# A change to a kernel

A Trainium2 kernel in raw Bass. Each change is traced through the code before it is run; then its result is given, and at the end why.

## The inputs

From the reference program:

~~~python
D_MODEL = 1024
BATCH = 1
SEQ = 1024
DEPTH = 2
N_META = 16
A_HEADS = 8
HEAD_DIM = 64
A_WIDTH = A_HEADS * HEAD_DIM
KV_RANK = 256
IDX_HEADS = 4
IDX_DIM = 64
TOPK_MAX = 256
Q_BLOCK = 128
ROPE_THETA = 500000.0
ROT_DIM = HEAD_DIM // 4
B_HEADS = 8
B_HEAD_DIM = 64
B_WIDTH = B_HEADS * B_HEAD_DIM
DECAY_LORA = 64
AAA_LORA = 64
MV_LORA = 32
GATE_LORA = 160
GN_EPS = 64e-5
FFN_HIDDEN = 4 * D_MODEL
NORM_EPS = 1e-6
A_COLS = A_WIDTH + KV_RANK + IDX_HEADS * IDX_DIM + IDX_DIM + IDX_HEADS
B_COLS = 3 * B_WIDTH + DECAY_LORA + AAA_LORA + GATE_LORA
IN_COLS = A_COLS + B_COLS
kernel_name = "hymba_dsa_rwkv7_hybrid_trunk"
~~~

The reference program's inputs, by name, type and shape:

~~~text
x: float32 [1, 1024, 1024]
meta_tokens: float32 [16, 1024]
norm_mix_pre: float32 [2, 1024]
norm_mix_post: float32 [2, 1024]
norm_ffn_pre: float32 [2, 1024]
norm_ffn_post: float32 [2, 1024]
w_in: float32 [2, 1024, 2916]
mu_shift: float32 [2, 1824]
kv_norm: float32 [2, 256]
w_uk: float32 [2, 256, 64]
w_uv: float32 [2, 256, 64]
idx_k_norm_g: float32 [2, 64]
idx_k_norm_b: float32 [2, 64]
time_w0: float32 [2, 512]
time_w2: float32 [2, 64, 512]
time_a0: float32 [2, 512]
time_a2: float32 [2, 64, 512]
time_g2: float32 [2, 160, 512]
time_k_k: float32 [2, 512]
time_k_a: float32 [2, 512]
time_r_k: float32 [2, 512]
ln_x_w: float32 [2, 512]
ln_x_b: float32 [2, 512]
w_in_vmix: float32 [1, 1024, 32]
mu_vmix: float32 [1, 32]
time_v0: float32 [1, 512]
time_v2: float32 [1, 32, 512]
w_o: float32 [2, 1024, 1024]
w_up: float32 [2, 1024, 4096]
w_down: float32 [2, 4096, 1024]
~~~

## The kernel

This version passes the check below. Parts that the changes do not touch are left out, as marked.

~~~python
from contextlib import ExitStack, contextmanager
import numpy as np
import concourse.bass as bass
from concourse import mybir
F32 = mybir.dt.float32
I32 = mybir.dt.int32
U8 = mybir.dt.uint8
ALU = mybir.AluOpType
ACT = mybir.ActivationFunctionType
P = 128
D = 1024
KT = D // P
SEQ, META = 1024, 16
T = SEQ + META
DEPTH = 2
SLICES, SW = 3, 348
W = SLICES * SW
CH = 64
NCH = -(-T // CH)
ZW = NCH * CH
HEAD = 64
TOPK = 256
KV = 256
FFN = 4 * D
MT_FFN = FFN // P
QB = 128
NQB = -(-T // QB)
FIRST_SEL = TOPK // QB
NSEL = NQB - FIRST_SEL
# ... lines 30 to 32 left out
NORM_EPS, GN_EPS = 1e-6, 64e-5
DECAY = float(np.exp(-0.5))
LEVELS = 6
# ... lines 36 to 42 stand in the diff
PCOL, NP_ = {}, 0
for _name, _n in PARAMS.items():
    PCOL[_name] = NP_
    NP_ += _n
CONSTS = dict(ident=P, ones=P, blockmean=P, rot=P, causal=P, strict=P, inv0=P, inv0t=P,
              levels=(LEVELS - 1) * P, incl=CH, nincl=CH, reset=ZW, shifts=31, eps=2)
# ... lines 49 to 57 left out
ARENA = KT * W + MT_FFN * W
U0, Z0 = 0, KT * W
SC0 = Z0 + NZ * ZW
SEL_W = [min(P * (b + 1), T) for b in range(NQB)]
SC_AT = [sum(SEL_W[FIRST_SEL:b]) for b in range(NQB)]
TAIL0 = SC0 + sum(SEL_W[FIRST_SEL:])
HID0 = KT * W
# ... lines 65 to 70 left out
H0 = MIX0 + KT * W
# ... lines 72 to 94 left out
def constants():
# ... lines 96 to 126 left out
    cos, sin = np.ones((P, W), np.float32), np.zeros((P, W), np.float32)
# ... lines 128 to 131 left out
class Tally:
    def __init__(self, eng, sems, **credit):
        self.eng, self.sems, self.n, self.i, self.per = eng, sems, dict(credit), None, {}
    def value(self, name, more=0):
        n = self.n[name] + more
        return self.i * self.per.get(name, 0) + n if self.i is not None and self.per.get(name, 0) else n
    def next(self, name, more=1):
        self.n[name] = self.n.get(name, 0) + more
        return self.value(name)
    def skip(self, name, more):
        self.n[name] = self.n.get(name, 0) + more
# ... lines 143 to 155 left out
def trunk(nc, h_in, units, small, params, consts, rope, out):
    with ExitStack() as ctx:
        def sb(name, cols, dt=F32):
            return ctx.enter_context(nc.sbuf_tensor(name, [P, cols], dt))
        arena = sb("arena", ARENA)
# ... lines 161 to 168 left out
        ps = ctx.enter_context(nc.psum_tensor("ps", [P, 8, 512], F32))
        h_dram = nc.dram_tensor("h_scratch", (KT, P, W), F32, kind="Internal").ap()
        att_dram = nc.dram_tensor("att_scratch", (P, 4, W), F32, kind="Internal").ap()
        v_dram = nc.dram_tensor("vfirst_scratch", (4, P, T), F32, kind="Internal").ap()
        names = (
            "dve_done", "act_done",
            "consts_in", "small_in", "h_loaded", "h_stored", "v_stored", "v_in", "att_stored", "att_in",
# ... lines 176 to 182 stand in the diff
            "pt_ready", "pt_out", "pv_ready", "osb_ready", "att_out", "mask_ready", "mask_spread", "attn_done", "z_all",
            "lora_in", "lora_ready", "lora_out", "kk_in", "kk_ready", "kk_out", "kk_sq",
            "rwkv_in", "scan_ready", "exp_ready", "bd_ready", "pairs_ready", "km_out", "m_ready", "mt_ready", "x_ready", "x_out",
            "mx_ready", "w_ready", "w_out", "u_mm", "u_out", "s_ready", "s_out", "y_out", "rwkv_done",
            "post_in", "post_ready", "vmix_ready")
        S = {n: ctx.enter_context(nc.semaphore(n)) for n in names}
        landed = [ctx.enter_context(nc.semaphore(f"unit_landed{k}")) for k in range(RING)]
        block = ctx.enter_context(nc.Block())
        def tile(base, k=0, n=W, stride=W):
            return arena[:, base + k * stride:base + k * stride + n]
        def four(base, n, stride=ZW):
            return arena[:, base:base + 4 * stride].rearrange("p (g n) -> p g n", n=stride)[:, :, 0:n]
        def z(j, n=W):
            return tile(Z0, j, n, ZW)
        def thirds(ap):
            return ap.rearrange("p (s n) -> p s n", s=SLICES)
        def banks(b):
            return ps[:, b:b + SLICES, 0:SW]
        def const(name):
            return cst[:, CCOL[name]:CCOL[name] + CONSTS[name]]
        def par(l, name, j=0, n=1):
            c = l * NP_ + PCOL[name] + j
            return prm[:, c:c + n]
        def ax(name, a=0, n=None):
            return aux[:, ACOL[name] + a:ACOL[name] + a + (n or AUX[name] - a)]
# ... lines 208 to 216 left out
        ident = const("ident")
        eps_norm, eps_gn = const("eps")[:, 0:1], const("eps")[:, 1:2]
        stage = arena[:, TAIL0:TAIL0 + 1 + W]
        rstd = arena[:, TAIL0:TAIL0 + W]
        junk = [arena[:, TAIL0 + 1048 + 264 * j:TAIL0 + 1048 + 264 * (j + 1)].bitcast(U8) for j in range(3)]
        mask01 = arena[:, TAIL0:TAIL0 + 2 * P]
        h_at = lambda k: tile(H0, k)
        mix_at = lambda k: tile(MIX0, k)
# ... lines 225 to 230 stand in the diff
        pt = [arena[:, PT0 + j * NQB * P:PT0 + (j + 1) * NQB * P].rearrange("p (b q) -> p b q", q=P)
              for j in range(2)]
        osb = arena[:, OSB0:OSB0 + 4 * P]
        att_t = arena[:, ATT0:ATT0 + 4 * P].rearrange("p (g q) -> p g q", g=4)
        flat = ps[:, :, :].rearrange("p b n -> p (b n)")
        relu = [arena[:, Z0 + NZA * ZW + 512 * j:Z0 + NZA * ZW + 512 * (j + 1)] for j in range(4)]
        yv = lambda g, n=W: tile(X_Y0, g, n, ZW)
        def sc(b):
            a = SC0 + SC_AT[b]
            return arena[:, a:a + SEL_W[b]]
        def rows(b):
            return min(QB, T - b * QB)
        def slice_(s):
            return slice(s * SW, (s + 1) * SW)
        logits = [(b, k0, min(512, SEL_W[b] - k0), h) for b in range(FIRST_SEL, NQB)
                  for k0 in range(0, SEL_W[b], 512) for h in range(4)]
# ... lines 247 to 252 stand in the diff
        @block.sync
        def _(sp):
            for k in range(RING):
                sp.dma_start(ring[:, k * D:(k + 1) * D], units[k]).then_inc(landed[k], 16)
            with sp.Fori(1, DEPTH * UNITS // RING) as i:
                for k in range(RING):
                    sp.wait_ge(S["unit_done"], i * RING + (k + 1 - RING))
                    sp.dma_start(ring[:, k * D:(k + 1) * D],
                                 units[bass.ds(i * RING + k, 1)].rearrange("a p n -> (a p) n")).then_inc(landed[k], 16)
        @block.gpsimd
        def _(pool):
            w = Tally(pool, S)
            def dma(o, i, name):
                nc.gpsimd.dma_start(o, i).then_inc(S[name], 16)
            dma(cst[:, :], consts, "consts_in")
            dma(prm[:, :], params, "consts_in")
            for k in range(KT):
# ... lines 270 to 281 stand in the diff
                        dma(v_dram[g], z(Z_V + g, T), "v_stored")
                for b in range(NQB):
                    n = rows(b)
                    if b == packed - 1:
                        pool.wait_ge(S["mask_ready"], w.next("mask_ready"))
                        r = rows(packed)
                        for h in range(1, 8):
                            a = SC0 + SC_AT[packed]
                            dma(arena[h * r:(h + 1) * r, a:a + T], sc(packed)[0:r], "mask_spread")
                    pool.wait_ge(S["att_out"], w.next("att_out"))
                    dma(att_dram[:, :, b * QB:b * QB + n], att_t[:, :, 0:n], "att_stored")
                if l:
                    pool.wait_ge(S["attn_done"], w.next("attn_done"))
                    for g in range(4):
                        dma(tile(X_KK0, g, T, ZW), v_dram[g], "v_in")
                pool.wait_ge(S["att_stored"], w.next("att_stored", 16 * NQB))
                pool.wait_ge(S["rwkv_done"], w.next("rwkv_done"))
                dma(four(X_A0, T), att_dram[:, :, 0:T], "att_in")
                if l == 0:
                    pool.wait_ge(S["v_stored"], w.next("v_stored", 64))
# ... lines 302 to 323 stand in the diff
                    for j in range(tiles_in):
                        pe.wait_ge(S["tile_out"], w.next("tile_out"))
                        b = SLICES * (j % 2)
                        for g in range(group):
# ... lines 328 to 344 stand in the diff
                pe.wait_ge(S[wait], w.next(wait))
                for s in range(SLICES):
                    ins = mm(ps[:, b + s, 0:SW], lhs, src[:, slice_(s)], start=True, stop=True)
                ins.then_inc(S[done], 1)
            def rotate(srcs):
                for j, src in enumerate(srcs):
                    one(const("rot"), src, SLICES * (j % 2), "rot_in", "rot_ready")
            def pe_chunk(w, odd):
# ... lines 353 to 402 left out
                for half in range(2):
                    pe.wait_ge(S["u_out"], w.next("u_out"))
                    for g in pairs(half):
# ... lines 406 to 410 left out
                        ins = mm(y, u_[:, g], lb[:, g], start=False, stop=True)
# ... lines 412 to 416 left out
                    pe_chunk(w, 1)
                pe_chunk(w, 0)
            pe.wait_ge(S["consts_in"], 32)
# ... lines 420 to 433 stand in the diff
                                              ident[64:68, 64:68])
                ins.then_inc(S["wi_ready"], 1)
                pe.wait_ge(S["idx_in"], w.next("idx_in"))
                for j, (b, k0, kn, h) in enumerate(logits):
                    pe.wait_ge(S["relu_ready"], w.next("relu_ready"))
                    r, n = HEAD * (h % 2), rows(b)
                    mm(ps[0:n, j % 4, 0:kn], z(Z_QI + h // 2)[r:r + HEAD, b * QB:b * QB + n],
                       z(Z_KI)[r:r + HEAD, k0:k0 + kn], start=True, stop=True).then_inc(S["logit_ready"], 1)
                pe.wait_ge(S["relu_ready"], w.value("relu_ready", 4))
                project(NZ - NZA, lambda k: tile(U0, k), base + NZA)
                pe.wait_ge(S["tile_out"], w.value("tile_out", 2))
# ... lines 445 to 509 left out
                pe.wait_ge(S["pt_out"], w.value("pt_out", 2))
# ... lines 511 to 527 left out
                pe.wait_ge(S["lora_out"], w.value("lora_out", 2))
# ... lines 529 to 533 left out
                for g in range(4):
                    c = slice(g * P, (g + 1) * P)
                    one(const("blockmean"), yv(g), 0, "post_in", "post_ready")
                    one(const("blockmean"), tile(X_S0, 0), SLICES, "post_in", "var_ready")
                    one(const("blockmean"), tile(X_S0, 2), 0, "post_in", "post_ready")
                    for s in range(SLICES):
                        mm(ps[:, 3 + s, 0:SW], ax("g2a")[:, c], z(Z_XG)[:, slice_(s)], start=True, stop=False)
                        ins = mm(ps[:, 3 + s, 0:SW], ax("g2b")[0:32, c], z(Z_MISC)[0:32, slice_(s)],
                                 start=False, stop=True)
                    ins.then_inc(S["post_ready"], 1)
# ... lines 544 to 556 stand in the diff
            go = nc.scalar.activation
            nc.scalar.sem_inc(S["tile_out"], 2)
            nc.scalar.sem_inc(S["relu_ready"], 4)
            nc.scalar.sem_inc(S["pt_out"], 2)
            nc.scalar.sem_inc(S["lora_out"], 2)
# ... lines 562 to 573 stand in the diff
                        act.wait_ge(S["unit_done"], w.next("unit_done", group))
                        go(thirds(dst(i * 2 + j)), banks(SLICES * j), func).then_inc(S["tile_out"], 1)
                        w.skip("tile_out", 1)
            def z_copies(count):
                with w.loop(count // 2, unit_done=2, tile_out=2, z_ready=2):
                    for j in range(2):
                        act.wait_ge(S["unit_done"], w.next("unit_done"))
                        act.wait_ge(S["z_ready"], w.next("z_ready"))
                        go(thirds(stage[:, 1:1 + W]), banks(SLICES * j), ACT.Copy).then_inc(S["tile_out"], 1)
                        w.skip("tile_out", 1)
            def act_factors(w, i, odd):
                cs = four(X_S0, ZW)[:, :, bass.ds(i * CH, CH)]
                go(cb4("ep%d" % odd, CH + 1)[:, :, 1:], cs, ACT.Exp, scale=-DECAY)
                go(cb4("en", CH), cs, ACT.Exp, scale=DECAY).then_inc(S["exp_ready"], 1)
            def act_chunk(w, i, odd, last=False):
# ... lines 589 to 591 left out
                go(cb4("bm"), bank4(5), ACT.Copy, scale=-1.0).then_inc(S["km_out"], 1)
# ... lines 593 to 600 left out
                for ready, dst, b, done in (("w_ready", "x", (0, 1), "w_out"), ("u_mm", "u", (2, 5), "u_out")):
                    for half in range(2):
                        act.wait_ge(S[ready], w.next(ready))
                        go(cb(dst, 512)[:, 256 * half:256 * (half + 1)], ps[:, b[half], 0:256],
                           ACT.Copy).then_inc(S[done], 1)
                act.wait_ge(S["s_ready"], w.next("s_ready", 2))
                go(four(X_Y0, ZW)[:, :, bass.ds(i * CH, CH)], bank4(3, CH), ACT.Copy).then_inc(S["y_out"], 1)
            act.wait_ge(S["consts_in"], 32)
# ... lines 609 to 622 stand in the diff
                    go(relu[j % 4][0:rows(b), 0:kn], ps[0:rows(b), j % 4, 0:kn], ACT.Relu).then_inc(S["relu_ready"], 1)
                z_copies(NZ - NZA)
                act.wait_ge(S["kv_ready"], w.next("kv_ready"))
                go(thirds(key), banks(0), ACT.Copy).then_inc(S["act_done"], 1)
                go(val[:, 0:8, :], ps[:, 3, :].rearrange("p (b d) -> p b d", d=HEAD), ACT.Copy)\
                    .then_inc(S["act_done"], 1)
                go(val[0:rows(8), 8, :], ps[0:rows(8), 4, 0:HEAD], ACT.Copy).then_inc(S["kv_out"], 1)
                w.skip("act_done", 2)
                turned = 0
                for u in range(len(jobs) + 3):
                    if u < len(jobs):
# ... lines 634 to 637 left out
                        go(sm[u % 3][0:n, 0:SEL_W[b]], sm[u % 3][0:n, 0:SEL_W[b]], ACT.Exp, scale=-1.0,
                           bias=stat[0:n, 16 + u % 3:17 + u % 3],
                           accum_out=stat[0:n, c:c + 1]).then_inc(S["prob_ready"], 1)
# ... lines 641 to 651 left out
                    if u >= 3 and jobs[u - 3][1] == 7:
                        b = jobs[u - 3][0]
                        act.wait_ge(S["pt_ready"], w.next("pt_ready"))
                        if b or l:
                            act.wait_ge(S["att_stored"], 16 * (l * NQB + b))
                        if b == packed:
                            n = rows(b)
                            heads = ps[:, 5 + turned % 2, 0:P].rearrange("p (g r q) -> p g r q", r=2, q=n)
                            go(att_t[0:HEAD, :, 0:n], heads[0:HEAD, :, 0], ACT.Copy).then_inc(S["act_done"], 1)
                            w.skip("act_done", 1)
                            go(att_t[HEAD:P, :, 0:n], heads[HEAD:P, :, 1], ACT.Copy).then_inc(S["pt_out"], 1)
                        else:
                            go(att_t, bank4(5 + turned % 2), ACT.Copy).then_inc(S["pt_out"], 1)
                        w.skip("pt_out", 1)
                        act.wait_ge(S["act_done"], w.value("act_done"))
                        act.wait_ge(S["pt_out"], w.value("pt_out"))
                        act.sem_inc(S["att_out"], 1)
                        turned += 1
                act.wait_ge(S["attn_done"], w.next("attn_done"))
                go(z(Z_LORA)[0:64], z(Z_LORA)[0:64], ACT.Tanh).then_inc(S["act_done"], 1)
                act.wait_ge(S["act_done"], w.next("act_done"))
                go(z(Z_XG), z(Z_XG), ACT.Sigmoid).then_inc(S["act_done"], 1)
                act.wait_ge(S["act_done"], w.next("act_done"))
                go(z(Z_MISC)[0:32], z(Z_MISC)[0:32], ACT.Sigmoid).then_inc(S["act_done"], 1)
                act.wait_ge(S["act_done"], w.next("act_done"))
                act.sem_inc(S["lora_in"], 1)
                outs = [(dst, name, g) for g in range(4) for dst, name in ((X_S0, "w0"), (X_A0, "a0"))]
                outs += [(X_Y0, "v0", g) for g in range(4)] if l else []
                for j, (dst, name, g) in enumerate(outs):
                    act.wait_ge(S["lora_ready"], w.next("lora_ready"))
                    go(thirds(tile(dst, g, W, ZW)), banks(SLICES * (j % 2)), ACT.Sigmoid,
                       bias=par(l, name, g), scale=1.0).then_inc(S["lora_out"], 1)
                    w.skip("lora_out", 1)
                act.wait_ge(S["kk_sq"], w.next("kk_sq"))
                go(four(X_Y0, W), four(X_Y0, W), ACT.Sqrt).then_inc(S["root_ready"], 1)
# ... lines 687 to 693 left out
                for g in range(4):
                    act.wait_ge(S["var_ready"], w.next("var_ready"))
# ... lines 696 to 711 stand in the diff
            for name, n in (("z_ready", 1), ("sq_used", 2), ("relu_used", 4), ("kk_out", 2),
                            ("s_out", 2)):
                nc.vector.sem_inc(S[name], n)
            w = Tally(dve, S, tile_out=2, relu_ready=4, z_ready=1, s_out=2, y_out=1)
# ... lines 716 to 726 stand in the diff
                do(v.tensor_tensor(dst, stage[:, 0:W], stage[:, 1:1 + W], ALU.subtract))
                v.scalar_tensor_tensor(dst, dst, prm[:, bass.ds(j + (l * NP_ + PCOL["mu"]), 1)],
                                              stage[:, 1:1 + W], ALU.mult, ALU.add).then_inc(S["z_ready"], 1)
                dve.wait_ge(S["z_ready"], w.next("z_ready"))
            def ropes(tiles_, tmp):
                dve.sem_inc(S["rot_in"], 1)
                for j, x in enumerate(tiles_):
                    if j + 1 < len(tiles_):
                        dve.sem_inc(S["rot_in"], 1)
                    dve.wait_ge(S["rot_ready"], w.next("rot_ready"))
                    do(v.tensor_tensor(thirds(tmp), banks(SLICES * (j % 2)), thirds(ax("sin")), ALU.mult))
                    do(v.tensor_tensor(x, x, ax("cos"), ALU.mult))
# ... lines 739 to 780 stand in the diff
                t, above, left = (a[0:n, j:j + 1] for a in (best, count, trial))
                if step == 0:
                    do(v.tensor_scalar(eq, x, t, None, ALU.is_equal))
                if step == 1:
                    do(v.tensor_scalar(x, x, t, None, ALU.is_gt, ALU.add, accum_out=above))
                if step == 2:
                    do(v.tensor_scalar(left, above, -1.0, float(TOPK), ALU.mult, ALU.add))
                if step == 3:
                    do(v.tensor_tensor_scan(pre, eq, eq, 0.0, ALU.add, ALU.max))
                if step == 4:
                    do(v.scalar_tensor_tensor(eq, pre, left, eq, ALU.is_le, ALU.mult))
                if step == 5:
                    do(v.tensor_tensor(x, x, eq, ALU.add))
                if step == 6:
                    do(v.tensor_scalar(x, x, -NEG, NEG, ALU.mult, ALU.add))
# ... lines 796 to 810 left out
            def dve_chunk(w, i, odd, last=False):
# ... lines 812 to 815 left out
                for half in range(2):
                    m, mt, off, abt = (half2(n, half) for n in ("m", "mt", "off", "abt"))
                    if half == 0:
                        v.tensor_tensor(cb4("abt"), bank4(0), over4(const("strict")), ALU.mult)\
                            .then_inc(S["dve_done"], 1)
                        abt_done = w.next("dve_done")
                    v.tensor_tensor(m, bank4(1)[:, 2 * half:2 * half + 2], over2(const("inv0")), ALU.mult)\
                        .then_inc(S["dve_done"], 1)
                    m_done = w.next("dve_done")
                    dve.wait_ge(S["dve_done"], abt_done)
                    v.tensor_tensor(off, abt, level[0], ALU.mult)
                    dve.wait_ge(S["dve_done"], m_done)
                    v.tensor_tensor(m, m, over2(ident), ALU.add).then_inc(S["m_ready"], 1)
                    do(v.tensor_tensor(mt, abt, over2(const("inv0t")), ALU.mult))
                    v.tensor_tensor(mt, mt, over2(ident), ALU.add).then_inc(S["mt_ready"], 1)
# ... lines 831 to 847 left out
                for half in range(2):
                    s_ = half2("s", half)
                    dve.wait_ge(S["s_ready"], w.next("s_ready"))
                    do(v.tensor_tensor(s_, s_, bank2(4, 7, half), ALU.add))
                    grown = cb4("ep%d" % odd, CH + 1)[:, 2 * half:2 * half + 2, CH:CH + 1].broadcast_to([P, 2, P])
                    v.tensor_tensor(s_, s_, grown, ALU.mult).then_inc(S["s_out"], 1)
# ... lines 854 to 880 stand in the diff
                dve.sem_inc(S["idx_in"], 1)
                for j, (b, k0, kn, h) in enumerate(logits):
                    n = rows(b)
                    dve.wait_ge(S["relu_ready"], w.next("relu_ready"))
                    o, r, c = sc(b)[0:n, k0:k0 + kn], relu[j % 4][0:n, 0:kn], wi[0:n, 4 * b + h:4 * b + h + 1]
                    if h == 0:
                        ins = v.tensor_scalar(o, r, c, None, ALU.mult)
                    else:
# ... lines 889 to 894 stand in the diff
                    do(v.tensor_tensor(d, d, const("causal")[0:n, 0:n], ALU.add))
                do(v.memset(stage[:, 0:1], 0.0))
                first_step()
# ... lines 898 to 907 stand in the diff
                do(v.tensor_copy(mask01[:, P:2 * P], const("causal")))
                do(v.memset(qx, 0.0))
                for r in (0, 1):
                    do(v.tensor_copy(qx.rearrange("p (g r q) -> p g r q", g=4, r=2)[HEAD * r:HEAD * (r + 1), :, r],
                                     four(Z0 + Z_Q * ZW, ZW)[HEAD * r:HEAD * (r + 1), :, packed * QB:T]))
                dve.sem_inc(S["attn_in"], 1)
                for u in range(len(jobs) + 2):
                    if u < len(jobs):
                        b, h = jobs[u]
                        n, k = jrows(b), SEL_W[b]
                        mask = mask01[0:n, (2 - 1 - b) * P:2 * P] if b < FIRST_SEL else sc(b)[0:n]
                        if b == packed:
                            dve.wait_ge(S["mask_spread"], w.next("mask_spread", 16 * 7))
                        dve.wait_ge(S["score_ready"], w.next("score_ready"))
                        c = (u % 2) * SLICES * 512
# ... lines 923 to 938 stand in the diff
                        b = jobs[u - 2][0]
                        dve.wait_ge(S["pv_ready"], w.next("pv_ready"))
                        if b == packed:
                            sums = stat[:, 8 * (b % 2):8 * (b % 2) + 1]
                            do(v.reciprocal(sums, sums))
                            v.tensor_scalar(osb[:, 0:P].rearrange("p (r d) -> p r d", r=2),
                                            ps[:, 7, 0:HEAD].unsqueeze(1).broadcast_to([P, 2, HEAD]), sums, None,
# ... lines 946 to 953 left out
                dve.wait_ge(S["att_stored"], 16 * (l + 1) * NQB)
                dve.sem_inc(S["attn_done"], 1)
# ... lines 956 to 964 left out
                dve.wait_ge(S["att_stored"], 16 * NQB * (l + 1))
                do(v.memset(four(X_S0, ZW)[:, :, W:ZW], 0.0))
                do(v.memset(four(X_A0, ZW)[:, :, W:ZW], 0.0))
                for g in range(4):
# ... lines 969 to 971 left out
                    dve.sem_inc(S["kk_in"], 1)
# ... lines 973 to 976 left out
                for g in range(4):
                    dve.wait_ge(S["kk_ready"], w.next("kk_ready"))
                    v.tensor_scalar(thirds(yv(g)), banks(SLICES * (g % 2)), float(HEAD), 1e-24, ALU.mult, ALU.max).then_inc(S["dve_done"], 1)
                    dve.wait_ge(S["dve_done"], w.next("dve_done"))
                    dve.sem_inc(S["kk_out"], 1)
                dve.sem_inc(S["kk_sq"], 1)
                dve.wait_ge(S["root_ready"], w.next("root_ready"))
# ... lines 984 to 995 left out
                dve.sem_inc(S["scan_ready"], 1)
                dve.sem_inc(S["rwkv_in"], 1)
# ... lines 998 to 1004 left out
                dve.wait_ge(S["y_out"], w.value("y_out"))
                dve.sem_inc(S["rwkv_done"], 1)
                dve.sem_inc(S["post_in"], 1)
                for g in range(4):
# ... lines 1009 to 1012 left out
                    dve.sem_inc(S["post_in"], 1)
                    do(v.scalar_tensor_tensor(t2, z(Z_R + g), par(l, "rk", g), z(Z_K + g), ALU.mult, ALU.mult))
                    dve.wait_ge(S["root_ready"], w.next("root_ready"))
                    dve.sem_inc(S["post_in"], 1)
                    do(v.reciprocal(t1, t1))
                    do(v.scalar_tensor_tensor(y, y, par(l, "lnw", g), t1, ALU.mult, ALU.mult))
                    dve.wait_ge(S["post_ready"], w.next("post_ready"))
                    do(v.scalar_tensor_tensor(thirds(t1), banks(0), float(HEAD), thirds(z(Z_V + g)), ALU.mult, ALU.mult))
                    do(v.scalar_tensor_tensor(y, y, par(l, "lnb", g), t1, ALU.add, ALU.add))
                    dve.wait_ge(S["post_ready"], w.next("post_ready"))
                    if g < 3:
                        dve.sem_inc(S["post_in"], 1)
                    do(v.tensor_tensor(thirds(y), thirds(y), banks(SLICES), ALU.mult))
# ... lines 1026 to 1050 stand in the diff
    from concourse import mybir as _mybir
    from concourse.bass_utils import run_bass_kernel_spmd as _run
    f = {k: _np.asarray(v) for k, v in inputs.items()}
    zeros = lambda *s: _np.zeros(s, _np.float32)
    h = _np.concatenate([f["meta_tokens"], f["x"][0], zeros(W - T, D)], axis=0).T.reshape(KT, P, W)
    def blocks(w):
        k, m = w.shape
        return w.reshape(k // D, KT, P, m // P, P).transpose(3, 0, 2, 1, 4).reshape(-1, P, D)
    def columns(l):
        w = f["w_in"][l]
        q, c, qi, ki, wi_, r, k, v, xw, xa, xg = _np.split(
# ... lines 1062 to 1087 left out
    consts, rope = constants()
# ... lines 1089 to 1099 left out
~~~

## The check

Each version is built for the chip and then run in the instruction-level simulator with its race detector on. The run must end, and the outputs must be finite and agree with the reference within bounds. A version can fail by a data race, a semaphore race, a deadlock, NaN or inf, wrong values, a read of memory that it has not written, or a refusal by the build. The simulator fills memory that was never written with NaN and refuses most reads of bytes that still belong to an earlier tile.

## Change 1, to the kernel above

~~~diff
--- before.py
+++ after.py
@@ -36,7 +36,7 @@
 Z_MISC, Z_KI, Z_QI, Z_C, Z_Q, Z_R, Z_K, Z_V, Z_LORA, Z_XG = 0, 1, 2, 4, 6, 10, 14, 18, 22, 23
 NZ = 24
 NZA = 12
-BITS_Z = 4
+BITS_Z = 3
 UNITS = NZ + KT + MT_FFN + KT * (FFN // D)
 PARAMS = dict(mix_pre=8, mix_post=8, ffn_pre=8, ffn_post=8, mu=NZ, kvn=2, ig=1, ib=1,
               w0=4, a0=4, kk=4, ka=4, rk=4, lnw=4, lnb=4, v0=4)
@@ -176,7 +176,7 @@
             "out_stored",
             "unit_done",
             "tile_out", "z_ready",
-            "sq_ready", "sq_used", "root_ready", "u_ready", "h_ready", "mix_ready", "hid_ready", "down_out",
+            "sq_ready", "sq_used", "root_ready", "u_ready", "h_ready", "mix_ready", "hid_ready",
             "rot_in", "rot_ready", "var_ready", "wi_ready", "wi_out", "c_ready",
             "idx_in", "logit_ready", "relu_ready", "relu_used",
             "kv_ready", "kv_out", "attn_in", "score_ready", "sm_ready", "prob_ready",
@@ -225,6 +225,8 @@
         f_at = lambda k: tile(U0, k)
         sq_at = [tile(SQ0, j) for j in range(2)]
         zsq = [z(22), z(23)]
+        sq_sum, sq_one = ax("cos", 0, W), ax("cos", W, W)
+        res_at = lambda k: tile(HID0, k)
         key = tile(KEY0)
         val = arena[:, VAL0:VAL0 + NQB * HEAD].rearrange("p (b d) -> p b d", d=HEAD)
         sm = [tile(SM0, j) for j in range(3)]
@@ -247,6 +249,7 @@
         assert 8 * rows(NQB - 1) == P
         packed = NQB - 1
         jobs = [(b, h) for b in range(packed) for h in range(8)] + [(packed, 7)]
+        selected = range(FIRST_SEL, NQB)
         jrows = lambda b: P if b == packed else QB
         qx = arena[:, QX0:QX0 + P]
         turns = lambda b: [(k0, min(4, b + 1 - k0)) for k0 in range(0, b + 1, 4)]
@@ -270,12 +273,12 @@
                 dma(h_at(k), h_in[k], "h_loaded")
             for l in range(DEPTH):
                 dma(ax("w2a2", 0, NA_ - 2 * W), small[l], "small_in")
-                dma(ax("cos", 0, 2 * W), rope, "small_in")
                 if l:
-                    pool.wait_ge(S["h_ready"], w.next("h_ready"))
                     for k in range(KT):
+                        pool.wait_ge(S["h_ready"], w.next("h_ready"))
                         dma(h_dram[k], h_at(k), "h_stored")
                     pool.wait_ge(S["h_stored"], w.next("h_stored", 16 * KT))
+                dma(ax("cos", 0, 2 * W), rope, "small_in")
                 pool.wait_ge(S["z_all"], w.next("z_all"))
                 if l == 0:
                     for g in range(4):
@@ -302,22 +305,22 @@
                 pool.wait_ge(S["mix_ready"], w.next("mix_ready"))
                 for k in range(KT):
                     dma(h_at(k), h_dram[k] if l else h_in[k], "h_loaded")
-                pool.wait_ge(S["h_ready"], w.next("h_ready"))
                 for k in range(KT):
+                    pool.wait_ge(S["h_ready"], w.next("h_ready"))
                     dma(h_dram[k], h_at(k), "h_stored")
                 pool.wait_ge(S["h_stored"], w.next("h_stored", 16 * KT))
-                pool.wait_ge(S["down_out"], w.next("down_out"))
+                pool.wait_ge(S["unit_done"], (l + 1) * UNITS - (FFN // D - 1))
                 for k in range(KT):
-                    dma(h_at(k), h_dram[k], "h_loaded")
-            pool.wait_ge(S["h_ready"], w.next("h_ready"))
+                    dma(res_at(k), h_dram[k], "h_loaded")
             for k in range(KT):
+                pool.wait_ge(S["h_ready"], w.next("h_ready"))
                 dma(out[k], h_at(k), "out_stored")
             pool.wait_ge(S["out_stored"], w.next("out_stored", 16 * KT))
         @block.tensor
         def _(pe):
             w = Tally(pe, S)
             mm = nc.tensor.matmul
-            def project(count, rhs, first, group=1):
+            def project(count, rhs, first, group=1, ready=None):
                 tiles_in = max(2, RING // group)
                 visits = tiles_in * group // RING
                 with w.loop(count // tiles_in, tile_out=tiles_in) as i:
@@ -328,17 +331,19 @@
                             u = j * group + g
                             pe.wait_ge(landed[u % RING], i * (16 * visits) + 16 * ((first + u) // RING + 1))
                             for k in range(KT):
+                                if ready is not None:
+                                    pe.wait_ge(S["u_ready"], ready + k + 1)
                                 for s in range(SLICES):
                                     ins = mm(ps[:, b + s, 0:SW],
                                              ring[:, (u % RING) * D + k * P:(u % RING) * D + (k + 1) * P],
                                              rhs(g * KT + k)[:, slice_(s)],
                                              start=(g == 0 and k == 0), stop=(g == group - 1 and k == KT - 1))
                             ins.then_inc(S["unit_done"], 1)
-            def norm_sums(count, sq):
+            def norm_sums(count, sq, b=0):
                 for k in range(count):
                     pe.wait_ge(S["sq_ready"], w.next("sq_ready"))
                     for s in range(SLICES):
-                        ins = mm(ps[:, s, 0:SW], const("ones"), sq[k % 2][:, slice_(s)],
+                        ins = mm(ps[:, b + s, 0:SW], const("ones"), sq[k % 2][:, slice_(s)],
                                  start=(k == 0), stop=(k == count - 1))
                     ins.then_inc(S["sq_used"], 1)
             def one(lhs, src, b, wait, done):
@@ -420,14 +425,13 @@
             for l in range(DEPTH):
                 base = l * UNITS
                 norm_sums(KT, sq_at)
-                pe.wait_ge(S["u_ready"], w.next("u_ready"))
-                project(NZA, lambda k: tile(U0, k), base)
+                project(NZA, lambda k: tile(U0, k), base, ready=2 * KT * l)
                 pe.wait_ge(S["small_in"], 32 * (l + 1))
                 pe.wait_ge(S["tile_out"], w.value("tile_out", 2))
-                norm_sums(2, zsq)
                 one(const("blockmean"), z(Z_KI), 0, "rot_in", "rot_ready")
-                one(const("blockmean"), z(20), SLICES, "rot_in", "var_ready")
-                rotate([z(Z_KI), z(Z_QI), z(Z_QI + 1)])
+                norm_sums(2, zsq, SLICES)
+                one(const("blockmean"), z(20), 0, "rot_in", "var_ready")
+                rotate([z(Z_QI), z(Z_QI + 1), z(Z_KI)])
                 for b in range(NQB):
                     n = rows(b)
                     ins = nc.tensor.transpose(ps[0:n, 6, 4 * b:4 * b + 4], z(Z_MISC)[64:68, b * QB:b * QB + n],
@@ -544,13 +548,12 @@
                 pe.wait_ge(S["mix_ready"], w.next("mix_ready"))
                 pe.wait_ge(S["att_in"], 16 * (l + 1))
                 project(KT, lambda k: tile(X_A0, k, W, ZW) if k < 4 else yv(k - 4), base + NZ)
+                norm_sums(1, [sq_sum])
                 norm_sums(KT, sq_at)
-                norm_sums(KT, sq_at)
-                pe.wait_ge(S["u_ready"], w.next("u_ready"))
-                project(MT_FFN, lambda k: tile(U0, k), base + NZ + KT)
+                project(MT_FFN, lambda k: tile(U0, k), base + NZ + KT, ready=2 * KT * l + KT)
                 pe.wait_ge(S["hid_ready"], w.next("hid_ready"))
                 project(KT, lambda k: tile(HID0, k), base + NZ + KT + MT_FFN, group=FFN // D)
-                norm_sums(KT, sq_at)
+                norm_sums(1, [sq_sum])
         @block.scalar
         def _(act):
             w = Tally(act, S)
@@ -562,12 +565,16 @@
             nc.scalar.sem_inc(S["y_out"], 1)
             for name, n in (("tile_out", 2), ("relu_ready", 4), ("pt_out", 2), ("lora_out", 2)):
                 w.skip(name, n)
-            def squares(count, src, sq, n):
+            def root(n, b=0):
+                act.wait_ge(S["sq_used"], w.value("sq_used", 2))
+                go(thirds(rstd), banks(b), ACT.Sqrt, bias=eps_norm, scale=1.0 / n).then_inc(S["root_ready"], 1)
+            def squares(count, src, sq, n, b=0, ready=False):
                 for k in range(count):
+                    if ready:
+                        act.wait_ge(S["h_ready"], w.next("h_ready"))
                     act.wait_ge(S["sq_used"], w.next("sq_used"))
                     go(sq[k % 2], src(k), ACT.Square).then_inc(S["sq_ready"], 1)
-                act.wait_ge(S["sq_used"], w.value("sq_used", 2))
-                go(thirds(rstd), banks(0), ACT.Sqrt, bias=eps_norm, scale=1.0 / n).then_inc(S["root_ready"], 1)
+                root(n, b)
             def copies(count, dst, func=ACT.Copy, group=1):
                 with w.loop(count // 2, unit_done=2 * group, tile_out=2) as i:
                     for j in range(2):
@@ -609,14 +616,12 @@
             for l in range(DEPTH):
                 if l == 0:
                     act.wait_ge(S["h_loaded"], w.next("h_loaded", 16 * KT))
-                else:
-                    act.wait_ge(S["h_ready"], w.next("h_ready"))
-                squares(KT, h_at, sq_at, D)
+                squares(KT, h_at, sq_at, D, ready=l > 0)
                 z_copies(NZA)
                 act.wait_ge(S["z_ready"], w.value("z_ready", 1))
-                squares(2, lambda k: z(Z_C + k), zsq, KV)
+                squares(2, lambda k: z(Z_C + k), zsq, KV, SLICES)
                 act.wait_ge(S["var_ready"], w.next("var_ready"))
-                go(thirds(z(21)), banks(SLICES), ACT.Sqrt, bias=eps_norm, scale=1.0).then_inc(S["root_ready"], 1)
+                go(thirds(z(21)), banks(0), ACT.Sqrt, bias=eps_norm, scale=1.0).then_inc(S["root_ready"], 1)
                 for j, (b, k0, kn, h) in enumerate(logits):
                     act.wait_ge(S["logit_ready"], w.next("logit_ready"))
                     act.wait_ge(S["relu_used"], w.next("relu_used"))
@@ -696,16 +701,17 @@
                     go(thirds(tile(X_S0, 1)), banks(SLICES), ACT.Sqrt, bias=eps_gn, scale=1.0)\
                         .then_inc(S["root_ready"], 1)
                 copies(KT, lambda k: arena[:, bass.ds(k * W + MIX0, W)])
-                act.wait_ge(S["tile_out"], w.value("tile_out"))
-                squares(KT, mix_at, sq_at, D)
-                act.wait_ge(S["h_ready"], w.next("h_ready"))
-                squares(KT, h_at, sq_at, D)
+                w.skip("sq_used", 1)
+                root(D)
+                squares(KT, h_at, sq_at, D, ready=True)
+                early = MT_FFN // 2
+                assert HID0 + early * W <= H0
+                copies(early, lambda k: arena[:, bass.ds(k * W + HID0, W)], ACT.Relu)
                 act.wait_ge(S["h_stored"], w.next("h_stored", 16 * KT * (1 if l == 0 else 2)))
-                copies(MT_FFN, lambda k: arena[:, bass.ds(k * W + HID0, W)], ACT.Relu)
+                copies(MT_FFN - early, lambda k: arena[:, bass.ds(k * W + (HID0 + early * W), W)], ACT.Relu)
                 copies(KT, lambda k: arena[:, bass.ds(k * W + U0, W)], group=FFN // D)
-                act.wait_ge(S["tile_out"], w.value("tile_out"))
-                act.sem_inc(S["down_out"], 1)
-                squares(KT, f_at, sq_at, D)
+                w.skip("sq_used", 1)
+                root(D)
         @block.vector
         def _(dve):
             v = nc.vector
@@ -716,11 +722,37 @@
             def do(ins):
                 ins.then_inc(S["dve_done"], 1)
                 dve.wait_ge(S["dve_done"], w.next("dve_done"))
-            def scale_all(l, count, src, dst, gain, root=None):
+            def normed(l, gain):
                 dve.wait_ge(S["root_ready"], w.next("root_ready"))
                 do(v.reciprocal(rstd, rstd))
-                for k in range(count):
-                    do(v.scalar_tensor_tensor(dst(k), src(k), par(l, gain, k), rstd, ALU.mult, ALU.mult))
+                for k in range(KT):
+                    v.scalar_tensor_tensor(tile(U0, k), h_at(k), par(l, gain, k), rstd, ALU.mult, ALU.mult)\
+                        .then_inc(S["u_ready"], 1)
+                w.skip("u_ready", KT)
+                dve.wait_ge(S["u_ready"], w.value("u_ready"))
+            def sum_squares(src):
+                for k in range(KT):
+                    dve.wait_ge(S["tile_out"], w.next("tile_out"))
+                    do(v.tensor_tensor(sq_one if k else sq_sum, src(k), src(k), ALU.mult))
+                    if k:
+                        do(v.tensor_tensor(sq_sum, sq_sum, sq_one, ALU.add))
+                dve.sem_inc(S["sq_ready"], 1)
+            def add_normed(l, src, gain, res):
+                dve.wait_ge(S["root_ready"], w.next("root_ready"))
+                do(v.reciprocal(rstd, rstd))
+                scaled = []
+                for k in range(KT + 1):
+                    if k < KT:
+                        v.scalar_tensor_tensor(src(k), src(k), par(l, gain, k), rstd, ALU.mult, ALU.mult)\
+                            .then_inc(S["dve_done"], 1)
+                        scaled.append(w.next("dve_done"))
+                    if k == 0:
+                        dve.wait_ge(S["h_loaded"], res_loaded)
+                    else:
+                        dve.wait_ge(S["dve_done"], scaled[k - 1])
+                        v.tensor_tensor(h_at(k - 1), res(k - 1), src(k - 1), ALU.add).then_inc(S["h_ready"], 1)
+                w.skip("h_ready", KT)
+                dve.wait_ge(S["h_ready"], w.value("h_ready"))
             def z_tile(l, j):
                 dve.wait_ge(S["tile_out"], w.next("tile_out"))
                 dst = arena[:, bass.ds(j * ZW + Z0, W)]
@@ -739,42 +771,46 @@
                     do(v.tensor_tensor(x, x, tmp, ALU.add))
             count, pos, best, cand, trial, acc, one_ = (sel[:, j * NSEL:(j + 1) * NSEL] for j in range(7))
             best_i, cand_i, acc_i, trial_i, ones_i = (a.bitcast(I32) for a in (best, cand, acc, trial, one_))
-            def count_ge():
+            def count_ge(blocks):
                 done = []
-                for b in range(FIRST_SEL, NQB):
-                    j, n = b - FIRST_SEL, rows(b)
+                for j, b in enumerate(blocks):
+                    n, c = rows(b), slice(b - FIRST_SEL, b - FIRST_SEL + 1)
                     if j >= len(junk):
                         dve.wait_ge(S["dve_done"], done[j - len(junk)])
-                    v.tensor_scalar(junk[j % 3][0:n, 0:SEL_W[b]], sc(b)[0:n], trial[0:n, j:j + 1], None,
-                                    ALU.is_ge, ALU.add, accum_out=count[0:n, j:j + 1]).then_inc(S["dve_done"], 1)
+                    v.tensor_scalar(junk[j % 3][0:n, 0:SEL_W[b]], sc(b)[0:n], trial[0:n, c], None,
+                                    ALU.is_ge, ALU.add, accum_out=count[0:n, c]).then_inc(S["dve_done"], 1)
                     done.append(w.next("dve_done"))
                 dve.wait_ge(S["dve_done"], done[-1])
             def first_step():
                 do(v.memset(sel[:, :], 0.0))
-                count_ge()
+                count_ge(selected)
                 do(v.tensor_scalar(pos, count, float(TOPK), None, ALU.is_ge))
                 do(v.tensor_scalar(acc_i, count, float(TOPK), None, ALU.is_lt))
                 do(v.tensor_scalar(best_i, acc_i, 31, None, ALU.logical_shift_left))
                 do(v.tensor_scalar(ones_i, pos, 0.0, 1.0, ALU.mult, ALU.add))
                 do(v.memset(count[:, NSEL - 1:NSEL], float(T)))
-            def bit_step(bit):
+            def bit_step(bit, blocks):
+                c = slice(blocks[0] - FIRST_SEL, blocks[-1] - FIRST_SEL + 1)
                 shift = const("shifts").bitcast(I32)[:, bass.ds(bit, 1)]
-                do(v.scalar_tensor_tensor(trial_i, ones_i, shift, best_i, ALU.logical_shift_left, ALU.bitwise_or))
-                count_ge()
-                do(v.scalar_tensor_tensor(acc_i, count, float(TOPK), pos, ALU.is_ge, ALU.is_equal))
-                do(v.scalar_tensor_tensor(best_i, acc_i, shift, best_i, ALU.logical_shift_left, ALU.bitwise_or))
-            def last_step():
-                lo, hi = count.bitcast(I32), trial.bitcast(I32)
-                do(v.tensor_scalar(lo, best_i, 0xFFFF, None, ALU.bitwise_and))
-                do(v.tensor_scalar(hi, best_i, 16, None, ALU.logical_shift_right))
+                do(v.scalar_tensor_tensor(trial_i[:, c], ones_i[:, c], shift, best_i[:, c],
+                                          ALU.logical_shift_left, ALU.bitwise_or))
+                count_ge(blocks)
+                do(v.scalar_tensor_tensor(acc_i[:, c], count[:, c], float(TOPK), pos[:, c], ALU.is_ge, ALU.is_equal))
+                do(v.scalar_tensor_tensor(best_i[:, c], acc_i[:, c], shift, best_i[:, c],
+                                          ALU.logical_shift_left, ALU.bitwise_or))
+            def last_step(b):
+                c = slice(b - FIRST_SEL, b - FIRST_SEL + 1)
+                lo, hi, up, under, found = (a[:, c] for a in (count.bitcast(I32), trial_i, cand_i, acc_i, best_i))
+                do(v.tensor_scalar(lo, found, 0xFFFF, None, ALU.bitwise_and))
+                do(v.tensor_scalar(hi, found, 16, None, ALU.logical_shift_right))
                 do(v.tensor_scalar(lo, lo, 1.0, None, ALU.add))
-                do(v.tensor_scalar(cand_i, lo, 16, None, ALU.logical_shift_right))
-                do(v.tensor_tensor(hi, hi, cand_i, ALU.add))
+                do(v.tensor_scalar(up, lo, 16, None, ALU.logical_shift_right))
+                do(v.tensor_tensor(hi, hi, up, ALU.add))
                 do(v.tensor_scalar(lo, lo, 0xFFFF, None, ALU.bitwise_and))
                 do(v.tensor_scalar(hi, hi, 16, None, ALU.logical_shift_left))
-                do(v.tensor_tensor(cand_i, hi, lo, ALU.bitwise_or))
-                do(v.tensor_scalar(acc_i, pos, 0.5, None, ALU.is_lt))
-                do(v.copy_predicated(best_i, acc_i, cand_i))
+                do(v.tensor_tensor(up, hi, lo, ALU.bitwise_or))
+                do(v.tensor_scalar(under, pos[:, c], 0.5, None, ALU.is_lt))
+                do(v.copy_predicated(found, under, up))
             def make_mask(b, step):
                 j, n, x = b - FIRST_SEL, rows(b), sc(b)[0:rows(b)]
                 eq, pre = z(Z_QI)[0:n, 0:SEL_W[b]], z(Z_QI + 1)[0:n, 0:SEL_W[b]]
@@ -854,27 +890,26 @@
                     dve.wait_ge(S["s_out"], w.next("s_out"))
             dve.wait_ge(S["consts_in"], 32)
             for l in range(DEPTH):
-                scale_all(l, KT, h_at, lambda k: tile(U0, k), "mix_pre")
-                dve.sem_inc(S["u_ready"], 1)
-                if l:
-                    dve.wait_ge(S["h_stored"], 16 * KT * 2)
+                normed(l, "mix_pre")
                 do(v.memset(stage[:, 0:1], 0.0))
-                do(v.memset(arena[:, Z0:Z0 + NZ * ZW].rearrange("p (k n) -> p k n", n=ZW)[:, :, W:ZW], 0.0))
+                assert Z0 + NZA * ZW <= H0
                 with w.loop(NZA, tile_out=1, dve_done=1, z_ready=1) as i:
                     z_tile(l, i)
                 dve.wait_ge(S["small_in"], 32 * (l + 1))
-                scale_all(l, 2, lambda k: z(Z_C + k), lambda k: z(Z_C + k), "kvn")
+                if l:
+                    dve.wait_ge(S["h_stored"], 16 * KT * 2)
+                do(v.memset(arena[:, Z0:Z0 + NZ * ZW].rearrange("p (k n) -> p k n", n=ZW)[:, :, W:ZW], 0.0))
                 ki = z(Z_KI)
                 dve.sem_inc(S["rot_in"], 1)
                 dve.wait_ge(S["rot_ready"], w.next("rot_ready"))
                 do(v.tensor_tensor(thirds(ki), thirds(ki), banks(0), ALU.subtract))
                 do(v.tensor_tensor(z(20), ki, ki, ALU.mult))
                 dve.sem_inc(S["rot_in"], 1)
-                dve.wait_ge(S["root_ready"], w.next("root_ready"))
+                dve.wait_ge(S["root_ready"], w.next("root_ready", 2))
                 do(v.reciprocal(z(21), z(21)))
                 do(v.scalar_tensor_tensor(ki, ki, par(l, "ig"), z(21), ALU.mult, ALU.mult))
                 do(v.tensor_scalar(ki, ki, par(l, "ib"), None, ALU.add))
-                ropes([ki, z(Z_QI), z(Z_QI + 1)], z(20))
+                ropes([z(Z_QI), z(Z_QI + 1), ki], z(20))
                 dve.wait_ge(S["wi_ready"], w.next("wi_ready"))
                 do(v.tensor_scalar(wi[:, 0:32], ps[:, 6, 0:32], 1.0 / 16, None, ALU.mult))
                 do(v.tensor_scalar(wi[0:rows(8), 32:36], ps[0:rows(8), 6, 32:36], 1.0 / 16, None, ALU.mult))
@@ -889,6 +924,12 @@
                         ins = v.scalar_tensor_tensor(o, r, c, o, ALU.mult, ALU.add)
                     ins.then_inc(S["relu_used"], 1)
                     dve.wait_ge(S["relu_used"], 4 + l * len(logits) + j + 1)
+                    if j in (8, 12, 16):
+                        part = rstd[:, slice_((j - 8) // 4)]
+                        do(v.reciprocal(part, part))
+                    if j in (20, 24):
+                        k = (j - 20) // 4
+                        do(v.scalar_tensor_tensor(z(Z_C + k), z(Z_C + k), par(l, "kvn", k), rstd, ALU.mult, ALU.mult))
                 for b in range(FIRST_SEL, NQB):
                     n = rows(b)
                     d = sc(b)[0:n, b * QB:b * QB + n]
@@ -898,10 +939,11 @@
                 with w.loop((NZ - NZA) // 2, tile_out=2, z_ready=2, dve_done=2 + BITS_Z * (3 + NSEL)) as i:
                     for j in range(2):
                         z_tile(l, i * 2 + (NZA + j))
-                        for k in range(BITS_Z // 2):
-                            bit_step(i * BITS_Z + (j * (BITS_Z // 2) + k))
+                        for k in range(1 + j):
+                            bit_step(i * BITS_Z + (j + k), selected)
                 dve.sem_inc(S["z_all"], 1)
-                bit = (NZ - NZA) // 2 * BITS_Z
+                found = (NZ - NZA) // 2 * BITS_Z
+                assert BITS_Z == 3 and found + 2 * 7 >= 31
                 dve.wait_ge(S["kv_out"], w.next("kv_out"))
                 ropes([key] + [z(Z_Q + j) for j in range(4)], z(Z_QI))
                 do(v.memset(mask01, 0.0))
@@ -923,16 +965,13 @@
                         v.tensor_tensor_reduce(sm[u % 3][0:n, 0:k], flat[0:n, c:c + k], mask, -HEAD ** -0.5,
                                                3.0e38, ALU.add, ALU.min, stat[0:n, 16 + u % 3:17 + u % 3])\
                             .then_inc(S["sm_ready"], 1)
-                        if b < FIRST_SEL and u % 2 == 0 and bit < 31:
-                            bit_step(bit)
-                            bit += 1
-                        if (b, h) == (FIRST_SEL - 1, 7):
-                            assert bit == 31
-                            last_step()
-                            for step in range(7):
-                                make_mask(FIRST_SEL, step)
-                        elif FIRST_SEL < b + 1 <= packed:
+                        if FIRST_SEL <= b + 1 <= packed:
                             make_mask(b + 1, h)
+                        if b + 2 <= packed:
+                            for bit in range(found + 2 * h, min(31, found + 2 * h + 2)):
+                                bit_step(bit, [b + 2])
+                            if h == 7:
+                                last_step(b + 2)
                         if b + 1 == packed and h == 7:
                             dve.sem_inc(S["mask_ready"], 1)
                     if u >= 2 and jobs[u - 2][1] == 7:
@@ -1026,25 +1065,18 @@
                 dve.wait_ge(S["att_in"], 16 * (l + 1))
                 do(v.memset(four(X_A0, ZW)[:, :, T:W], 0.0))
                 dve.sem_inc(S["mix_ready"], 1)
-                w.skip("tile_out", KT)
-                dve.wait_ge(S["h_loaded"], w.next("h_loaded", 16 * KT * (2 if l == 0 else 1)))
-                scale_all(l, KT, mix_at, mix_at, "mix_post")
-                for k in range(KT):
-                    do(v.tensor_tensor(h_at(k), h_at(k), mix_at(k), ALU.add))
-                dve.sem_inc(S["h_ready"], 1)
-                scale_all(l, KT, h_at, lambda k: tile(U0, k), "ffn_pre")
-                dve.sem_inc(S["u_ready"], 1)
+                sum_squares(mix_at)
+                res_loaded = w.next("h_loaded", 16 * KT * (2 if l == 0 else 1))
+                add_normed(l, mix_at, "mix_post", h_at)
+                normed(l, "ffn_pre")
                 with w.loop(MT_FFN, tile_out=1, dve_done=1) as i:
                     dve.wait_ge(S["tile_out"], w.next("tile_out"))
                     x = arena[:, bass.ds(i * W + HID0, W)]
                     do(v.tensor_tensor(x, x, x, ALU.mult))
                 dve.sem_inc(S["hid_ready"], 1)
-                w.skip("tile_out", KT)
-                scale_all(l, KT, f_at, f_at, "ffn_post")
-                dve.wait_ge(S["h_loaded"], w.next("h_loaded", 16 * KT))
-                for k in range(KT):
-                    do(v.tensor_tensor(h_at(k), h_at(k), f_at(k), ALU.add))
-                dve.sem_inc(S["h_ready"], 1)
+                sum_squares(f_at)
+                res_loaded = w.next("h_loaded", 16 * KT)
+                add_normed(l, f_at, "ffn_post", res_at)
 def kernel(**inputs):
     import numpy as _np
     import concourse.bacc as _bacc
~~~

### Trace

1. Hunks in order.
- `BITS_Z` 4→3; `down_out` is removed.
- New names: `sq_sum`/`sq_one` (aux cos/sin), `res_at` (hid tiles 0..7), `selected`.
- Pool: the rope load moves behind the `h_stored` wait; `h_ready` is per tile; the reload into `res_at` waits on `unit_done`.
- PE: `u_ready` is per k; `norm_sums` takes a bank; the indexer matmuls are reordered; post norms use `sq_sum`.
- ACT: `root` is split out; `h_ready` is per tile; banks swap; FFN copies are split around `h_stored`.
- DVE: `normed`, `sum_squares`, `add_normed`; per-block `bit_step`/`last_step`; the `h_stored` wait and pad memset move behind the z loop; kvn scaling moves into the logits loop; bits 18..30 move into attention.

2. `u_ready`. Each `normed` adds 8. PE waits 1..8, 9..16, 17..24, 25..32 from `2*KT*l` and `2*KT*l+KT`. The first matmul into bank 0 follows `u_ready`, which follows `root_ready`, so the Sqrt has read the bank. Counts match.

3. `h_ready` and `h_loaded`. Each `add_normed` adds 8. Pool waits 1..8, 9..16, 17..24, 25..32. ACT waits 1..8, 9..16, 17..24. Loads total 128, 256, 384, 512, 640, and `res_loaded` is 256, 384, 512, 640. No deadlock arises from these.

4. `sq_used` and `sq_ready`. `norm_sums(1, ...)` adds one, matched by `w.skip("sq_used", 1)`, so `root` at value+2 waits for exactly that matmul. DVE's `sq_ready` follows the eighth `tile_out`, so banks 0-2 are drained before PE writes the sum. ACT's next `sq_ready` follows `h_ready`, so the two incrementing engines are ordered.

5. `sq_sum` over cos/sin. Can the layer-1 rope DMA hit PE's read of `sq_sum`? It follows `h_ready` 16, which follows `root_ready`, which follows that matmul's `sq_used`. DVE itself writes `sq_sum` after its own `ropes`. The rope load is still the second increment of 16 per layer, so `small_in` 32 and 64 hold.

6. `res_at` reload. `UNITS` = 24+8+32+32 = 96, and the wait is 96−3 = 93 (189 in layer 1). Units 93..96 form the last output tile, and unit 93 (g=0) is the last reader of hid tiles 0..7. The Trainium skill (TensorE: Matmul & The Clock Gate) states that matmuls start and end in program order, so all earlier readers are done too. Whether `SQ0` overlaps `res_at` is decided in lines left out.

7. Early FFN copies. Tiles 0..15 lie below `H0` by the assertion and are written after `unit_done`, hence after `u_ready` and the mix reads. The other 16 wait `h_stored` 128 or 384, which equals the stores issued by then.

8. Indexer reorder. The mean goes to bank 0, the c-norm to banks 3-5, and the variance to bank 0 after the second `rot_in`, given once DVE's subtract has completed. `root_ready` +2 covers both Sqrts before the first `rotate` matmul. `ki` is finished before `ropes` begins. `rstd` is inverted at j = 8, 12, 16 (three slices) and used at j = 20, 24. There are 13×4 = 52 logits; relu 51 waits `relu_used` 52, meaning DVE item 47, so the next `stage` copy cannot overtake those reads.

9. Bit search. Trip i does bits 3i, 3i+1, 3i+2; the last trip ends at 17 and `found` = 18. The `dve_done` step is 2+3×(3+7) = 32, as declared. Job (0,0) does bits 18, 19 of block 2; h=6 does bit 30; h=7 runs `last_step(2)`. `make_mask(2, h)` runs at b=1 on column 0 while `bit_step` uses column 1. Block 8 is searched at b=6 and masked at b=7, before `mask_ready`. `count_ge` waits `done[-1]`, so reuse of `junk[0]` is ordered. The values stay the same.

10. The moved `h_stored` wait. The old code had `dve.wait_ge(S["h_stored"], 16 * KT * 2)` ahead of the z loop, so everything behind `z_ready` followed the layer-1 store `dma(h_dram[k], h_at(k), "h_stored")`. The wait now sits after the loop. Who writes h's bytes in that window? DVE's z tiles 0..11 end at 8352+12×1088 = 21408 ≤ `H0`. DVE's `z(20)` and the pad memset follow the moved wait. ACT's `z(21)` follows `var_ready`, and `relu` follows `idx_in`; both come later. ACT's `squares(2, ..., zsq, KV, SLICES)` remains.

11. Addresses in fp32 columns. W = 1044, `Z0` = 8352, ZW = 1088. `z(22)` spans 32288..33332 and `z(23)` spans 33376..34420. The new assertion gives `H0` ≥ 8352+16×1044 = 25056, so h ends at 33408 or later. `TAIL0` = 34464+5264 = 39728. `normed` reads `rstd` (39728..40772) together with h, and the arena ends at 41760, so h ends by 39728 and `H0` ≤ 31376. Columns 31376..33408 are therefore h for every allowed `H0`, and `z(22)` lies wholly inside them.

12. Ordering of the `zsq[0]` write in layer 1. ACT's waits since the top of the layer are `h_ready` 9..16, `sq_used`, `unit_done` and `z_ready`.
- `w.value("z_ready", 1)` is met by the twelfth `z_tile`, which DVE issues before its `small_in` and `h_stored` waits.
- The two `sq_used` waits are met, through the credit of 2, by the last two matmuls of the top norm.
- `unit_done` comes from `project(NZA, ...)`, which waits on `landed`, `tile_out` and `u_ready` only.
- PE's `small_in` 64 does imply `h_stored`, but it stands after that projection, and nothing ACT awaits before the Square comes after it.

The Trainium skill (DMA: Bandwidth & Descriptors) gives the full completion count as the ordering a kernel has over a DMA. No chain carries that count to ACT here. The store's read of `h_at` and ACT's write of `z(22)` are unordered.

13. Layer 0 has no top store, and the readers of h there precede `u_ready`, so the same write is safe on the first pass.

14. Weighing. Semaphore totals balance and the selection logic is preserved. A failure of the two new `H0` assertions depends on lines left out, as does an `SQ0` overlap. The missing edge of step 12 follows from printed lines and is absent on every schedule. The store probably finishes long before in time, so values could come out right, but the detector should report the SBUF write-after-read early in layer 1. The forecast is a data race.

Verdict before the run: it fails with a data race (chance of passing: 10 in 100).

### Result

The version failed with a data race.

~~~text
RaceCondition: Single-core race (core 0)
WRITE(arena) without proper synchronization with prior op READ(arena) that updates h_stored to 208, but this WRITE only waited on h_stored >= 128. The prior op is SDMA packets on SWDGE queue 0 (qPoolDynamic) engines 0,1,2,3,4,5,6,7,8,9,10,11,12,13,14,15 (#62 on engine 0).
Prior Instruction I-195 :  PL DMACopy wait:S[h_ready]>=13 out=[dt.float32@h_scratch_set+534528:[[1044, 128], [1, 1044]]] in=[dt.float32@arena_set+31760:[[41760, 128], [1, 1044]]] queue=qPoolDynamic mode=Copy oob_is_err=True cce_op=AluOpType.bypass single_packet=False ant_dge_precooked=False  update:S[h_stored]+=16
Current Instruction I-7003 : ACT Activation wait:S[sq_used]>=29 out=[dt.float32@arena_set+32288:[[41760, 128], [1, 1044]]] in=[dt.float32@arena_set+12704:[[41760, 128], [1, 1044]], 0, 1, 0] func=ActivationFunctionType.Square  update:S[sq_ready]++1
~~~

## Trying a fix

Step 12's race: the Activation Square at 32288 is `z(22)`. The prior read at 31760, under `h_ready` 13, is the fifth top store, taking `h_stored` to 208. ACT holds only layer 0's 128. It needs 256 before both `zsq` writes, without changing its running tally.

~~~diff
--- before.py
+++ after.py
@@ -620,4 +620,6 @@
                 z_copies(NZA)
                 act.wait_ge(S["z_ready"], w.value("z_ready", 1))
+                if l:
+                    act.wait_ge(S["h_stored"], 16 * KT * 2)
                 squares(2, lambda k: z(Z_C + k), zsq, KV, SLICES)
                 act.wait_ge(S["var_ready"], w.next("var_ready"))
~~~

The full count of 256 orders all eight top stores before `z(22)` and `z(23)` are written. Those stores need only `h_ready` 9..16, already given, so no cycle forms. The literal count leaves ACT's later tally at 384. The fifth tile at 31760 puts `H0` at 27584, which satisfies both assertions. The main risk is a later fault that the early stop hid, in attention or in the left-out lines. Chance of passing: 87 in 100.

The patched version passed the check.

The run confirms that waiting for 256 before both `zsq` writes closes the race, and that no later fault had been hidden; the patched version was not run on a chip. The patch cures the fault. It gives up only the overlap of ACT's c-norm squares with the top stores; the moved DVE wait and z loop stay. Moving DVE's wait back ahead of the z loop would restore the old order as well, but it would take back that part of the change; it was not run.

## Why change 1 failed

Before the change, DVE waited for `h_stored` ahead of the z loop. ACT's wait for the loop's last `z_ready` therefore carried that count to the `zsq` squares, although ACT had no wait of its own. After the change `z_ready` arrives without it.

The deciding rule comes from the Trainium skill (DMA: Bandwidth & Descriptors): the ordering a kernel has over a DMA is its full completion count.

A chip has no ordering here either: a late store would put squares into `h_dram`, which is later reloaded as the residual. How often that would happen was not run.

The trace in hindsight. Steps 10 to 12 decided it: the moved wait, the bound placing `z(22)` inside h, and the list of ACT's waits. One line of step 1 is overstated: it says bits 18..30 move into attention, but with `BITS_Z = 4` the kernel before the change already searched bits 24..30 there, so only bits 18..23 move. This did not bear on the result. Step 11 bounded `H0` without the left-out value of `MIX0`; the fifth tile at 31760 in the message gives 27584, which satisfies both new assertions. Steps 6 and 14 left the `SQ0` overlap with `res_at` to left-out lines; the patched version keeps that layout and the simulator reports nothing there. "The store probably finishes long before" in step 14 is a guess, not run.

To carry over. When a semaphore wait is moved later on one engine, list every access on other engines that was ordered only through that engine's later increments. Then check whether any of them conflicts with the awaited work, for example a write to bytes that the work reads or writes, a read of bytes that it writes, or, in PSUM, any access by another engine to a bank and quadrant that the work uses.
